# A change to a kernel

A Trainium2 kernel in Tile. Each change is traced through the code before it is run; then its result is given, and at the end why.

## The inputs

From the reference program:

~~~python
D_MODEL = 1024
BATCH = 1
SEQ = 256
DEPTH = 1
SSD_EXPAND = 2
SSD_D_INNER = SSD_EXPAND * D_MODEL
SSD_HEAD_DIM = 64
SSD_N_HEADS = SSD_D_INNER // SSD_HEAD_DIM
SSD_N_GROUPS = 4
SSD_HEADS_PER_GROUP = SSD_N_HEADS // SSD_N_GROUPS
SSD_D_STATE = 128
SSD_CONV_WIDTH = 4
SSD_CONV_DIM = SSD_D_INNER + 2 * SSD_N_GROUPS * SSD_D_STATE
DT_MIN = 0.001
DT_MAX = 0.1
A_MIN = 1.0
A_MAX = 16.0
RET_N_HEADS = 8
RET_QK_HEAD_DIM = D_MODEL // RET_N_HEADS
RET_V_HEAD_DIM = 2 * RET_QK_HEAD_DIM
RET_QK_DIM = RET_N_HEADS * RET_QK_HEAD_DIM
RET_V_DIM = RET_N_HEADS * RET_V_HEAD_DIM
ROPE_BASE = 10000.0
MAX_POS_OFFSET = 4096
CHUNK = 128
FFN_DIM = 2816
FFN_RESIDUAL_WEIGHT = 0.5
N_MOD = 9
EPS = 1e-6
MIX_IN_SIZES = (SSD_D_INNER, SSD_CONV_DIM, SSD_N_HEADS, RET_QK_DIM, RET_QK_DIM,
                RET_V_DIM, RET_V_DIM, D_MODEL, D_MODEL)
MIX_IN_DIM = sum(MIX_IN_SIZES)
kernel_name = "hybrid_ssd_retention_macaron_adaln"
~~~

The reference program's inputs, by name, type and shape:

~~~text
x: float32 [1, 256, 1024]
c: float32 [1, 1024]
positions: int32 [1, 256]
ada_w: float32 [1, 1024, 9216]
ada_b: float32 [1, 9216]
norm_ffn1_w: float32 [1, 1024]
ffn1_w_in: float32 [1, 1024, 5632]
ffn1_w_out: float32 [1, 2816, 1024]
norm_mix_w: float32 [1, 1024]
mix_w_in: float32 [1, 1024, 13344]
mix_gate_b: float32 [1, 2048]
ssd_conv_w: float32 [1, 4, 3072]
ssd_conv_b: float32 [1, 3072]
ssd_dt_bias: float32 [1, 32]
ssd_a_log: float32 [1, 32]
ssd_d: float32 [1, 32]
ssd_norm_w: float32 [1, 2048]
ret_norm_w: float32 [1, 2048]
w_br_ssd: float32 [1, 2048, 1024]
w_br_ret: float32 [1, 2048, 1024]
mix_w_out: float32 [1, 1024, 1024]
norm_ffn2_w: float32 [1, 1024]
ffn2_w_in: float32 [1, 1024, 5632]
ffn2_w_out: float32 [1, 2816, 1024]
norm_final_w: float32 [1024]
~~~

## The kernel

This version passes the check below. Parts that the changes do not touch are left out, as marked.

~~~python
import math
from contextlib import ExitStack
import contextlib
import numpy as np
import concourse.bacc as bacc
import concourse.bass as bass
import concourse.tile as tile
from concourse import mybir
from concourse._compat import with_exitstack
from concourse.bass_utils import run_bass_kernel_spmd
F32 = mybir.dt.float32
F32R = mybir.dt.float32r
I32 = mybir.dt.int32
AF = mybir.ActivationFunctionType
ALU = mybir.AluOpType
P = 128
T = 256
D = 1024
KD = D // P
FFN = 2816
NF = FFN // P
DI = 2048
NH = 32
EPS = 1e-6
N_MOD = 9
C_Z, C_XS, C_B, C_C, C_DT = 0, 2048, 4096, 4608, 5120
C_Q, C_K, C_V, C_G, C_GS, C_GR = 5152, 6176, 7200, 9248, 11296, 12320
MIX_IN = 13344
V_N1, V_N2, V_N3, V_AB = 0, 8, 16, 24
V_CW, V_CB = 96, 192
V_GB, V_SN, V_RN = 216, 232, 248
V_DS, V_DTB, V_AL = 264, 280, 312
N_VEC = 344
U_ROW = 320
HALVES_AT = {"still": (6, 1056), "alike": (48, 1072)}
K_TRI, K_M = 0, 128
K_INV, K_SGN = 256, 257
N_CONST = 258
H_ID, H_N1, H_AB = KD * T, KD * T + P, KD * T + P + KD
N_HEAD = H_AB + 2 * KD
STAGE_BUFS = 4
HALF_BUFS = 4
SLOTS = 17
WIDE_BUFS = 5
F1 = 8
ORDER = (
# ... lines 47 to 57 left out
def constants():
    c = np.zeros((P, N_CONST), np.float32)
    i = np.arange(P)
    c[:, K_TRI:K_TRI + P] = i[:, None] <= i[None, :]
    c[:, K_M:K_M + P] = 1.0 / D
    c[:, K_INV] = 10000.0 ** (-(i % 64) / 64.0)
    c[:, K_SGN] = np.where(i < 64, -1.0, 1.0)
    lg = np.log1p(-np.exp2(-5.0 - np.arange(8)))
    rel = np.arange(T)[None, :] - i[:, None]
    dm = np.where(rel >= 0, np.exp(lg[:, None, None] * np.maximum(rel, 0)), 0.0) * P ** -0.5
    dm = np.ascontiguousarray(dm.transpose(1, 0, 2).reshape(P, 8 * T)).astype(np.float32)
    return c, dm
@with_exitstack
def layer(ctx: ExitStack, tc: tile.TileContext, a, out, packing):
    nc = tc.nc
    pe, act, dve = nc.tensor, nc.scalar, nc.vector
    cst = ctx.enter_context(tc.tile_pool(name="cst", bufs=1))
    wp = ctx.enter_context(tc.tile_pool(name="wp", bufs=1))
    sp = ctx.enter_context(tc.tile_pool(name="sp", bufs=1))
    dp = ctx.enter_context(tc.tile_pool(name="dp", bufs=1, space=bass.MemoryType.DRAM))
    pp = ctx.enter_context(tc.tile_pool(name="pp", bufs=4, space=bass.MemoryType.PSUM))
    pm = ctx.enter_context(tc.tile_pool(name="pm", bufs=4, space=bass.MemoryType.PSUM))
    for tag, n, bufs in (("am", KD, 2), ("g", KD, 2), ("eb", 4, 1), ("gap", 8, 1)):
        sp.tile([P, n], F32, tag=tag, name=tag, bufs=bufs)
    uid = [0]
    def nm(s):
        uid[0] += 1
        return f"{s}_{uid[0]}"
    def proj_ps():
        return pp.tile([P, 2, T], F32, tag="proj", name=nm("proj"))
    def misc_ps():
        return pm.tile([P, 512], F32, tag="misc", name=nm("misc"))
    def stage():
        return wp.tile([P, 2048], F32, tag="wst", name=nm("wst"), bufs=STAGE_BUFS)
    used = {}
    def fetch(st, w, lay):
        n, at_ = st.shape[1], used.get(w, 0)
        used[w] = at_ + P * n
        packing.append((w, at_, n, lay))
        nc.sync.dma_start(st, a[w][at_:at_ + P * n].rearrange("(p n) -> p n", p=P))
    def load(w, r0, nk, c0, ncol):
        st = stage()[:, :nk * ncol]
        fetch(st, w, lambda m: m[r0:r0 + nk * P, c0:c0 + ncol].reshape(nk, P, ncol)
              .transpose(1, 0, 2))
        return st.rearrange("p (k n) -> p k n", k=nk)
    def weight_halves(kind="still"):
        t = wp.tile([P, 2048 + 64], F32R, tag="wh", name=nm("wh"), bufs=HALF_BUFS)
        return tuple(t[:, at_:at_ + 1024] for at_ in HALVES_AT[kind])
    def half(v, kind="still"):
        nk, n = v.shape[1], v.shape[2]
        hi, lo = weight_halves(kind)
        hi = hi[:, :nk * n].rearrange("p (k n) -> p k n", k=nk)
        lo = lo[:, :nk * n].rearrange("p (k n) -> p k n", k=nk)
        act.copy(hi, v)
        dve.tensor_tensor(lo, v, hi.bitcast(F32), ALU.subtract)
        return hi, lo
    def split_into(hi, lo, src):
        cast = act.copy(hi, src).ins
        return cast, dve.tensor_tensor(lo, src, hi.bitcast(F32), ALU.subtract).ins
    def mm3(o, l, r, first, last, skip=False, turned=False):
        if turned:
            pe.matmul(o, l[1], r[0], start=False, stop=False, skip_group_check=skip)
            pe.matmul(o, l[0], r[0], start=False, stop=False, skip_group_check=skip)
            pe.matmul(o, l[0], r[1], start=False, stop=False, skip_group_check=skip)
            return
        pe.matmul(o, l[0], r[0], start=first, stop=False, skip_group_check=skip)
        pe.matmul(o, l[0], r[1], start=False, stop=False, skip_group_check=skip)
        pe.matmul(o, l[1], r[0], start=False, stop=last, skip_group_check=skip)
    def at(pair, *idx):
        return pair[0][idx], pair[1][idx]
    def wide_at(u, kt):
        return u[2][:, kt, :], u[3][:, kt, :]
    al = slice(None)
    k = cst.tile([P, N_CONST], F32, name="k")
    head = cst.tile([P, N_HEAD], F32, name="head")
    h = head[:, :KD * T].rearrange("p (f t) -> p f t", f=KD)
    ident = head[:, H_ID:H_ID + P]
    triu = k[:, K_TRI:K_TRI + P]
    mean_m = k[:, K_M:K_M + P]
    dve.memset(head[:, :1], 0.0)
    ones = cst.tile([P, P], F32, name="ones")
    dve.memset(ones, 1.0)
    epsc = cst.tile([P, 1], F32, name="epsc")
    dve.memset(epsc, EPS)
    phase = {"load": None, "uses": []}
    def table(name):
        ins = act.preload_act_table_set(name).ins
        for u_ in phase["uses"]:
            tc.add_manual_dep(ins, u_.name, mybir.DependencyInfo(
                mybir.DependencyClass.NoSync, mybir.DependencyReason.DATA), reason="table order")
        phase.update(load=ins, uses=[])
    def lookup(*args, **kw):
        with tc.issue_after(phase["load"]):
            phase["uses"].append(act.activation(*args, **kw).ins)
    col = cst.tile([P, N_VEC], F32, name="col")
    cb = cst.tile([P, D], F32, name="cb")
    raw = cst.tile([P, N_MOD, KD], F32, name="raw")
    modc = cst.tile([P, N_MOD, KD], F32, name="modc")
    rope_c = cst.tile([P, T], F32, name="ropec")
    rope_s = cst.tile([P, T], F32, name="ropes")
    def ada_dots(st, j, f0):
        for i in range(st.shape[1]):
            dve.scalar_tensor_tensor(st[:, i, :], st[:, i, :], 1.0, cb, ALU.mult, ALU.mult,
                                     accum_out=raw[:, j, f0 + i:f0 + i + 1])
    def ada_rows(st, j, f0):
        n = st.shape[1] // D
        fetch(st, "ada_w", lambda m: m[:, j * D + f0 * P:j * D + (f0 + n) * P].T
              .reshape(n, P, D).transpose(1, 0, 2))
        return st.rearrange("p (f k) -> p f k", f=n)
    ada_room = [stage]
    def ada_piece(j, k2):
        ada_dots(ada_rows(ada_room[0](), j, 2 * k2), j, 2 * k2)
        if k2 == KD // 2 - 1:
            dve.tensor_tensor(modc[:, j, :], raw[:, j, :],
                              col[:, V_AB + j * KD:V_AB + (j + 1) * KD], ALU.add)
    ada_todo = [(j, k2) for j in (2, 4, 3, 5, 7, 6, 8) for k2 in range(KD // 2)]
    def ada_next(*which):
        if ada_todo and (not which or ada_todo[0][0] in which):
            ada_piece(*ada_todo.pop(0))
    def rstd(parts, mean):
        ps = misc_ps()
        for i, s in enumerate(parts):
            pe.matmul(ps[:, :T], mean, s, start=i == 0, stop=i == len(parts) - 1)
        rs = sp.tile([P, T], F32, tag="rs", name=nm("rs"), bufs=2)
        t = sp.tile([P, T], F32, tag="rt", name=nm("rt"), bufs=2)
# ... lines 183 to 189 left out
    def new_u():
        full = [sp.tile([P, KD, U_ROW], F32R, tag=n, name=nm(n), bufs=1) for n in ("uh", "ul")]
        return tuple(t[:, :, :T] for t in full) + tuple(t[:, :, :T + 2] for t in full)
    def u_tile(u, f, t, jsh):
        sh = modc[:, jsh, f:f + 1]
        act.activation(u[0][:, f, :], t, AF.Identity, bias=sh)
        dve.scalar_tensor_tensor(u[1][:, f, :], t, sh, u[0][:, f, :].bitcast(F32),
                                 ALU.add, ALU.subtract)
    sums = []
    def square_add(f):
        if f == 0:
            sums[:] = [sp.tile([P, T], F32, tag="ssum", name=nm("ssum"), bufs=1)]
            act.activation(sums[0], h[:, f, :], AF.Square)
            return
        sq = sp.tile([P, T], F32, tag="sq", name=nm("sq"), bufs=2)
        act.activation(sq, h[:, f, :], AF.Square)
        if f < KD - 1:
            dve.tensor_tensor(sums[0], sums[0], sq, ALU.add)
        else:
            sums.append(sq)
    def scale_col(vn, jsc):
        am = sp.tile([P, KD], F32, tag="am", name=nm("am"), bufs=2)
        dve.scalar_tensor_tensor(am, modc[:, jsc, :], 1.0, col[:, vn:vn + KD], ALU.add, ALU.mult)
        return am
    ready = []
    def modulated(ha, u, jsh, w, cols, at_kt=(1, 1), c_next=None):
        rs = []
        ps = early_project(w, cols, u, at_kt, lambda: rs.append(rstd(sums, mean_m)))
        rs = rs[0]
        if c_next is not None:
            st = load(w, 0, KD, c_next, 256)
            ready.append(half(st[:, :, :P]))
        for f in range(KD):
            t = ha(f)
            dve.tensor_tensor(t, t, rs, ALU.mult)
            u_tile(u, f, t, jsh)
        if c_next is not None:
            ready.append(half(st[:, :, P:]))
        b = sp.tile([P, 4], F32, tag="eb", name=nm("eb"), bufs=1)
# ... lines 229 to 232 left out
    def early_project(w, cols, u, at_kt, between):
        sts = [load(w, 0, KD, c0, 256) for c0 in cols]
        ps = [proj_ps().rearrange("p f t -> p (f t)") for _ in range(2)]
        ps += [misc_ps() for _ in range(2)]
        for kh in range(2):
            hv = [half(st[:, 4 * kh:4 * kh + 4, :]) for st in sts]
            for kk in range(4):
                kt = 4 * kh + kk
                for i in range(2):
                    if (kt, i) == at_kt:
                        between()
                    for f in range(2):
                        mm3(ps[2 * i + f][:, :T + 2], at(hv[i], al, kk, slice(f * P, (f + 1) * P)),
                            wide_at(u, kt), kt == 0, kt == KD - 1)
        return ps
    def pair_halves(w, c0):
        st = load(w, 0, KD, c0, 256)
        return [half(st[:, :, f * P:(f + 1) * P]) for f in range(2)]
    def pair_project(w, c0, u, ready=None):
        st = None if ready else load(w, 0, KD, c0, 256)
        ps = proj_ps()
        for f in range(2):
            hv = ready[f] if ready else half(st[:, :, f * P:(f + 1) * P])
            for kt in range(KD):
                mm3(ps[:, f, :], at(hv, al, kt), at(u, al, kt), kt == 0, kt == KD - 1,
                    turned=kt == 4)
        return ps
    def swiglu(fp, pg, pu, ah, alo, f0):
        n = pg.shape[1]
        s = fp.tile([P, 2, T], F32, tag="s", name=nm("s"), bufs=2)[:, :n, :]
        lookup(s, pg, AF.Silu)
        dve.tensor_tensor(s, s, pu, ALU.mult)
        return split_into(ah[:, f0:f0 + n, :], alo[:, f0:f0 + n, :], s)[1]
    def residual(jg, factor, am, ha, u, jsh):
        g = sp.tile([P, KD], F32, tag="g", name=nm("g"), bufs=2)
        dve.tensor_scalar(g, modc[:, jg, :], factor, None, ALU.mult)
        def shift():
            split_into(u[2][:, :, T:], u[3][:, :, T:],
                       modc[:, jsh, :].unsqueeze(2).broadcast_to([P, KD, 2]))
        def done(f, ps):
            if f == KD - 2:
                shift()
            dve.scalar_tensor_tensor(h[:, f, :], ps, g[:, f:f + 1], h[:, f, :], ALU.mult, ALU.add)
            square_add(f)
            act.activation(ha(f), h[:, f, :], AF.Copy, scale=am[:, f:f + 1])
            act.activation(u[0][:, f, :], h[:, f, :], AF.Copy, scale=am[:, f:f + 1])
            dve.tensor_tensor(u[1][:, f, :], ha(f), u[0][:, f, :].bitcast(F32), ALU.subtract)
        return done
    def contract(w, nk, acts, done, each=lambda: None):
        for f2 in range(KD // 2):
            ps = [proj_ps(), proj_ps()]
            for k0 in range(0, nk, 8):
                kn = min(8, nk - k0)
                st = load(w, k0 * P, kn, f2 * 256, 256)
                halved = {}
                last = kn if f2 or nk > 8 else 6
                todo = [(f, range(last)) for f in range(2)] + [(f, range(last, kn)) for f in range(2)]
                for f, kts in todo if last < kn else todo[:2]:
                    if f not in halved:
                        halved[f] = half(st[:, :, f * P:(f + 1) * P])
                    for kt in kts:
                        mm3(ps[f][:, 0, :], at(halved[f], al, kt), acts(k0 + kt),
                            k0 + kt == 0, k0 + kt == nk - 1, turned=kt == 4)
                    if k0 + kn == nk and kn - 1 in kts:
                        done(f2 * 2 + f, ps[f][:, 0, :])
                each()
    w1 = "ffn1_w_in"
    with (tc.tile_pool(name="ep", bufs=1) as ep,
          tc.manual_schedule(engines={e.engine for e in (pe, act, dve, nc.sync)})):
        table("silu_and_others")
        crow = ep.tile([1, D], F32, name="crow")
        nc.sync.dma_start(crow, a["c"])
        for queue, c0, c1 in ((act, 0, 4 * T), (nc.sync, 4 * T, N_HEAD)):
            queue.dma_start(head[:, c0:c1], a["head"][:, c0:c1])
        sts, wst = [], []
        def block(kt):
            ada, w = ep.tile([P, 2 * D], F32, tag="ada", name=nm("ada"), bufs=4), stage()
            def rows(i):
                return ada_rows(ada[:, i * D:(i + 1) * D], 1 - i, kt)
            def cols(*js):
                fetch(w[:, js[0] * F1 * P:(js[-1] + 1) * F1 * P], w1, lambda m: np.stack(
                    [m[kt * P:(kt + 1) * P, j * FFN:j * FFN + F1 * P] for j in js], axis=1))
            scale = rows(0)
            if kt == 1:
                cols(0)
            shift = rows(1)
            for js in ((0,), (1,)) if kt == 0 else ((1,),) if kt == 1 else ((0, 1),):
                cols(*js)
            sts.append((scale, shift))
            wst.append(w.rearrange("p (j n) -> p j n", j=2))
        def warm(n):
            ps = misc_ps()
            for i in range(n):
                pe.matmul(ps[:, :P], ones, ones, start=True, stop=True)
        for kt in range(3):
            block(kt)
        mean1 = ep.tile([P, P], F32, name="mean1")
        dve.memset(mean1, 1.0 / D)
        bn1 = ep.tile([P, KD], F32, name="bn1")
        cps, stat = [misc_ps() for _ in range(2)], misc_ps()
        for q in range(2):
            pe.matmul(cps[q], ones[0:1, :], crow[:, q * 512:(q + 1) * 512], start=True, stop=True)
        for i in range(2):
            f0 = 4 * i
            sq = ep.tile([P, 4, T], F32, tag="sq2", name=nm("sq2"), bufs=2)
# ... lines 338 to 346 left out
            for f in range(2 - i):
                for tt in range(2):
                    pe.matmul(stat[:, tt * P:(tt + 1) * P], sq[:, f, tt * P:(tt + 1) * P], mean1,
                              start=i == f == tt == 0, stop=i == tt == 1, skip_group_check=True)
        warm(1)
        u = new_u()
        am = sp.tile([P, KD], F32, tag="am", name=nm("am"), bufs=2)
        def halves(kt):
            return tuple(zip(*[weight_halves() for _ in range(2)]))
        def highs(kt, hw, j):
            act.copy(hw[0][j], wst[kt][:, j, :])
        def lows(kt, hw, j):
            dve.tensor_tensor(hw[1][j], wst[kt][:, j, :], hw[0][j].bitcast(F32), ALU.subtract)
        def scale_col1(kt):
            act.activation(am[:, kt:kt + 1], raw[:, 1, kt:kt + 1], AF.Identity,
                           bias=bn1[:, kt:kt + 1], scale=head[:, H_N1 + kt:H_N1 + kt + 1])
        def shift_col1(kt):
            act.activation(modc[:, 0, kt:kt + 1], raw[:, 0, kt:kt + 1], AF.Identity,
                           bias=head[:, H_AB + kt:H_AB + kt + 1])
        def normed(kt, rb):
            xn = ep.tile([P, T], F32, tag="xn", name=nm("xn"), bufs=2)
            dve.scalar_tensor_tensor(xn, h[:, kt, :], am[:, kt:kt + 1], rb, ALU.mult, ALU.mult)
            return xn
        def u_high(kt, xn):
            act.activation(u[0][:, kt, :], xn, AF.Identity, bias=modc[:, 0, kt:kt + 1])
        def u_low(kt, xn):
            if kt > 4:
                dve.tensor_tensor(u[1][:, kt, :], xn, u[0][:, kt, :].bitcast(F32), ALU.subtract)
                return
            dve.scalar_tensor_tensor(u[1][:, kt, :], xn, modc[:, 0, kt:kt + 1],
                                     u[0][:, kt, :].bitcast(F32), ALU.add, ALU.subtract)
        def first_mms(kt, hw):
            tiles = [(j, f) for j in range(2) for f in range(F1)]
            if kt == KD - 1:
                tiles.sort(key=lambda jf: jf[1] // 2)
            for w, x in ((0, 0), (0, 1), (1, 0)):
                for j, f in tiles:
                    pe.matmul(banks[f // 2][j][:, f % 2, :], hw[w][j][:, f * P:(f + 1) * P],
                              u[x][:, kt, :], start=kt == w == x == f % 2 == 0,
                              stop=kt == KD - 1 and w == f % 2 == 1, skip_group_check=True)
        ada_dots(sts[0][0], 1, 0)
        r = ep.tile([P, 2], F32, name="r2")
# ... lines 389 to 394 left out
        ps = misc_ps()
        for c in range(2):
            pe.matmul(ps[:, c * P:(c + 1) * P], r[:, c:c + 1].broadcast_to([P, P]), ident,
                      start=True, stop=True)
        warm(3)
# ... lines 400 to 404 left out
        rb = ep.tile([P, T], F32, name="rb")
        act.copy(rb, ps[:, :T])
        table("silu_and_others")
        lows(0, hw, 0)
# ... lines 409 to 412 left out
        for kt in range(KD):
            if kt + 3 < KD:
                block(kt + 3)
            if kt + 1 < KD:
                hw_next = halves(kt + 1)
                ada_dots(sts[kt + 1][0], 1, kt + 1)
                if kt > 3:
                    highs(kt + 1, hw_next, 0)
                    scale_col1(kt + 1)
                    highs(kt + 1, hw_next, 1)
                else:
                    scale_col1(kt + 1)
                    highs(kt + 1, hw_next, 0)
# ... lines 426 to 429 left out
                if kt > 3:
                    act.activation(xn, xn, AF.Identity, bias=modc[:, 0, kt + 1:kt + 2])
                else:
                    highs(kt + 1, hw_next, 1)
                lows(kt + 1, hw_next, 0)
# ... lines 435 to 438 left out
    with tc.tile_pool(name=nm("fp"), bufs=1, reuse_waits="tile") as fp:
        ah = fp.tile([P, NF, T], F32R, name=nm("ah"))
        alo = fp.tile([P, NF, T], F32R, name=nm("al"))
        nT = fp.tile([P, KD, T], F32, name="nT")
        ada_room[0] = lambda: fp.tile([P, 2 * D], F32, tag="ada", name=nm("ada"), bufs=3)
        with tc.manual_schedule(engines={act.engine, dve.engine}):
            ready[:] = pair_halves(w1, F1 * P)
            for p2 in range(3):
                swiglu(fp, banks[p2][0], banks[p2][1], ah, alo, 2 * p2)
        swiglu(fp, banks[3][0], banks[3][1], ah, alo, 6)
        nc.sync.dma_start(col, a["vecs"])
        nc.sync.dma_start(k, a["consts"])
        for p2 in range(4, NF // 2):
            f0 = 2 * p2
            pg = pair_project(w1, f0 * P, u, ready if p2 == 4 else None)
            pu = pair_project(w1, FFN + f0 * P, u)
            swiglu(fp, pg, pu, ah, alo, f0)
            ada_next(2, 4)
            if p2 == 8:
                posi = fp.tile([P, T], I32, name="posi")
                nc.sync.dma_start(posi, a["positions"].broadcast_to([P, T]))
                wk = fp.tile([P, 3, T], F32, name="wk")
                ang, rn, rr = wk[:, 0, :], wk[:, 1, :], wk[:, 2, :]
                dve.tensor_copy(ang, posi)
                dve.tensor_scalar(ang, ang, k[:, K_INV:K_INV + 1], None, ALU.mult)
                c1 = 6.28125
                c2 = float(np.float32(math.floor((2 * math.pi - c1) * 2 ** 20) / 2 ** 20))
                c3 = float(np.float32(2 * math.pi - c1 - c2))
                magic = 1.5 * 2 ** 23
                hpi = float(np.float32(math.pi / 2))
                pi_lo = 3.1415925
                for dst, quarter in ((rope_s, 0.0), (rope_c, 0.25)):
                    dve.tensor_scalar(rn, ang, 1 / (2 * math.pi), quarter, ALU.mult, ALU.add)
                    dve.tensor_scalar(rn, rn, magic, None, ALU.add)
                    dve.tensor_scalar(rn, rn, magic, None, ALU.subtract)
                    dve.scalar_tensor_tensor(rr, rn, -c1, ang, ALU.mult, ALU.add)
                    dve.scalar_tensor_tensor(rr, rn, -c2, rr, ALU.mult, ALU.add)
                    dve.scalar_tensor_tensor(rr, rn, -c3, rr, ALU.mult, ALU.add)
# ... lines 477 to 484 left out
        am = scale_col(V_N2, 4)
        contract("ffn1_w_out", NF, lambda kt: (ah[:, kt, :], alo[:, kt, :]),
                 residual(2, 0.5, am, lambda f: nT[:, f, :], u, 3), lambda: ada_next(3, 5))
        first = modulated(lambda f: nT[:, f, :], u, 3, "mix_w_in", (C_Z, C_Z + 256))
    ada_room[0] = stage
    with tc.tile_pool(name="mx", bufs=1, reuse_waits="tile") as mx:
        def slot(shape, dt=F32, name="s"):
            return mx.tile(shape, dt, tag="slot", name=nm(name), bufs=SLOTS)
        def slot2():
            return slot([P, 4, T], F32R), slot([P, 4, T], F32R)
        def small(shape, tag, bufs=1):
            return mx.tile(shape, F32, tag=tag, name=nm(tag), bufs=bufs)
        def wide(shape, dt=F32):
            return mx.tile(shape, dt, tag="m", name=nm("m"), bufs=WIDE_BUFS)
# ... lines 499 to 502 left out
        rows = dp.tile([2, NH, P], F32, name="rows")
        def conv_pair(f0, dst):
# ... lines 505 to 508 left out
            t = mx.tile([P, 2, T], F32, tag="cv", name=nm("cv"), bufs=2)
            for f in range(2):
                def wc(tap):
                    i = V_CW + tap * 24 + f0 + f
                    return col[:, i:i + 1]
# ... lines 514 to 522 left out
        def need(t):
            if now[0] != t:
                now[0] = t
                table(table_of[t])
# ... lines 527 to 529 left out
        def dt_tile():
            st = load(w_in, 0, KD, C_DT, NH)
            wd = weight_halves()[0][:, :KD * 2 * NH].rearrange("p (k n) -> p k n", k=KD)
            split_into(wd[:, :, :NH], wd[:, :, NH:], st)
            ps = proj_ps()
            for kt in range(KD):
                uh, ul = at(u, al, kt)
                if kt:
                    pe.matmul(ps[:NH, 0, :], wd[:, kt, :NH], ul, start=False, stop=False)
                pe.matmul(ps[:2 * NH, 0, :], wd[:, kt, :], uh, start=kt == 0, stop=kt == KD - 1)
                if not kt:
                    pe.matmul(ps[:NH, 0, :], wd[:, kt, :NH], ul, start=False, stop=False)
            work = wide([P, 12, NH])
            both, ahead = work[:2 * NH, 10], work[:, 11]
            dve.tensor_tensor(both, ident[:2 * NH, :NH], ident[:2 * NH, NH:2 * NH], ALU.add)
            dtr = wide([2 * NH, T])
            act.copy(dtr, ps[:2 * NH, 0, :])
            dt_parts.append((work, both, ahead, dtr))
        def dt_steps(work, both, ahead, dtr):
            need("e")
            ps = misc_ps()
            for c in range(2):
                pe.matmul(ps[:, c * NH:(c + 1) * NH], dtr[:, c * P:(c + 1) * P], both,
                          start=True, stop=True)
            v, e, s1, s2, pl = (work[:, 2 * i:2 * i + 2] for i in range(5))
# ... lines 555 to 572 left out
        def conv(p2):
            need("s")
            if p2 < 8:
                if p2 % 2 == 0:
                    xs[p2 // 2] = slot([P, 4, T])
                dst = xs[p2 // 2]
            else:
                dst = bT if p2 < 10 else cT
            conv_pair(2 * p2, dst[:, p2 % 2 * 2:p2 % 2 * 2 + 2, :])
        def silu_half(key, c0, p2):
            need("s")
            if p2 == 0:
                zs[key] = slot([P, 4, T])
            if key == ("z", 0):
                for f in range(4):
                    lookup(zs[key][:, f, :], first[f][0], AF.Silu, bias=first[f][1])
                return
            ps = pair_project(w_in, c0 + p2 * 256, u)
            lookup(zs[key][:, 2 * p2:2 * p2 + 2, :], ps, AF.Silu)
            if key == ("z", 2):
                zs_last[0] = phase["uses"][-1]
# ... lines 594 to 596 left out
        def bc_products():
            cbm = slot([P, 4, 2, P])
            for g2 in range(2):
                ps = misc_ps()
                for gg in range(2):
                    g = g2 * 2 + gg
                    pe.matmul(ps[:, gg * T:(gg + 1) * T], bT[:, g, :P], cT[:, g, :],
                              start=True, stop=True)
                ps = ps.rearrange("p (g c l) -> p g c l", g=2, c=2)
                dve.tensor_tensor(cbm[:, g2 * 2:g2 * 2 + 2, 0, :], ps[:, :, 0, :],
                                  triu.unsqueeze(1).broadcast_to([P, 2, P]), ALU.mult)
                act.copy(ahead[:, g2 * 2:g2 * 2 + 2, :], ps[:, :, 1, :])
            ps = misc_ps()
            for g in range(4):
                pe.matmul(ps[:, g * P:(g + 1) * P], bT[:, g, P:], cT[:, g, P:],
                          start=True, stop=True)
            dve.tensor_tensor(cbm[:, :, 1, :], ps.rearrange("p (g l) -> p g l", g=4),
                              triu.unsqueeze(1).broadcast_to([P, 4, P]), ALU.mult)
            cbs.append(cbm)
        ones_r = mx.tile([P, P], F32R, tag="onesr", name="onesr", bufs=1)
        def decays():
            act.copy(ones_r, ones)
            ps = misc_ps()
            for c in range(2):
                pe.matmul(ps[:, c * NH:(c + 1) * NH], triu, av[:, c, :], start=True, stop=True)
            dve.tensor_copy(cs, ps[:, :64].rearrange("p (c h) -> p c h", c=2))
            ps = misc_ps()
            pe.matmul(ps[:, :NH], ones, av[:, 0, :], start=True, stop=True)
            dve.tensor_tensor(dend, ps[:, :NH], cs[:, 0, :], ALU.subtract)
            ps = misc_ps()
            for c in range(2):
                pe.matmul(ps[:NH, c * P:(c + 1) * P], av[:, c, :], triu, start=True, stop=True)
            rw = wide([NH, T])
            dve.tensor_copy(rw, ps[:NH, :T])
            nc.gpsimd.dma_start(rows.rearrange("c h l -> h c l"),
                                rw.rearrange("h (c l) -> h c l", c=2))
        turned, merged, zs_last, summed, squared = {}, [None], [None], {}, {}
        def behind(ins):
            return tc.issue_after(ins) if ins else contextlib.nullcontext()
        def ssd_turn(g):
            xd = slot([P, 2, 512])
            blocks = xd.rearrange("p c (b n) -> p (c b) n", b=4)
            with behind(merged[0] if g == 2 else None):
                dve.transpose(blocks.rearrange("p b (f q) -> p b f q", f=4),
                              xs[g].rearrange("p f (b t) -> p b f t", b=8))
            xD = dp.tile([8, 32, 512], F32, name=nm("xD"))
            for i in range(4):
                nc.gpsimd.dma_start(xD[:, :, i * P:(i + 1) * P].rearrange("b t n -> t b n"),
                                    blocks[32 * i:32 * i + 32])
            nc.gpsimd.dma_start(xd, xD.rearrange("(c b) t n -> (b t) c n", c=2))
            turned[g] = xd
        def ssd_states(g):
            st, xd = turned.pop(g), slot([P, 2, 512])
            for c in range(2):
                to = xd[:, c, :].rearrange("p (f h i q) -> p h i f q", h=2, i=2, f=4)
# ... lines 652 to 661 left out
        def mask_rows(g):
            ec = small([P, 512], "ec", 2)
            m = [wide([P, 8, P]) for _ in range(2)]
            masks[g] = ec, m
            for c in range(2):
                nc.gpsimd.dma_start(m[c], rows[c:c + 1, 8 * g:8 * g + 8, :].broadcast_to([P, 8, P]))
            for hh in range(2):
                src = rows[1:2, 8 * g:8 * g + 8, :].rearrange("o (i two) l -> two o i l", two=2)[hh]
                nc.gpsimd.dma_start(ec[hh * 64:hh * 64 + 64, :].rearrange("p (i l) -> p i l", i=4),
                                    src.broadcast_to([64, 4, P]))
        def ssd_masks(g, c):
# ... lines 673 to 676 left out
            for hl in range(8):
                hd = 8 * g + hl
                with behind((squared[2] if c else zs_last[0]) if g == 3 else None):
                    act.activation(m[c][:, hl, :], m[c][:, hl, :], AF.Relu,
                                   bias=cs[:, c, hd:hd + 1], scale=-1.0)
# ... lines 682 to 684 left out
        def mask_scores(g):
            for c in range(2):
                with behind(summed.get(g - 1) if g < 3 else None):
                    dve.tensor_tensor(masks[g][1][c], masks[g][1][c],
                                      cbs[0][:, g, c, :].unsqueeze(1).broadcast_to([P, 8, P]),
                                      ALU.mult)
        def ssd_back(g):
            (xd, xe), (ec, m) = states.pop(g), masks.pop(g)
            for f2 in range(2):
                py = misc_ps()
                for f in range(2):
                    for hh in range(2):
                        hl = (f2 * 2 + f) * 2 + hh
                        for c in range(2):
                            pe.matmul(py[hh * 64:hh * 64 + 64, f * T + c * P:f * T + (c + 1) * P],
                                      xd[:, c, hl * 64:hl * 64 + 64], m[c][:, hl, :],
                                      start=True, stop=True)
# ... lines 702 to 707 left out
            for f in range(4):
                pe.matmul(po[:, f * P:(f + 1) * P], xe[:, f * P:(f + 1) * P], ahead[:, g, :],
                          start=True, stop=True)
            dve.tensor_tensor(ec, ec, po, ALU.mult)
# ... lines 712 to 714 left out
        def mean_halves(n, s):
            hi, lo = (mx.tile([P, T], F32R, tag=t, name=nm(t), bufs=1) for t in ("sqh", "sql"))
            cast = act.activation(hi, s, AF.Copy, scale=1.0 / n).ins
            low = dve.scalar_tensor_tensor(lo, s, 1.0 / n, hi.bitcast(F32), ALU.mult, ALU.subtract)
            return (hi, lo), cast, low.ins
        def norm_a(g):
            y, sz = xs[g], zs["z", g]
            dve.tensor_tensor(y, y, sz, ALU.mult)
            squared[g] = act.activation(sz, y, AF.Square).ins
            dve.tensor_tensor(sz[:, 0:2, :], sz[:, 0:2, :], sz[:, 2:4, :], ALU.add)
            dve.tensor_tensor(sz[:, 0, :], sz[:, 0, :], sz[:, 1, :], ALU.add)
            halves["s", g], _, summed[g] = mean_halves(512, sz[:, 0, :])
        def norm_b(g):
            need("e")
            y = xs.pop(g)
            zs.pop(("z", g))
            rs = rstd(halves.pop(("s", g)), ones_r)
            for f in range(4):
                i = V_SN + 4 * g + f
                dve.scalar_tensor_tensor(y[:, f, :], y[:, f, :], col[:, i:i + 1], rs,
                                         ALU.mult, ALU.mult)
            hl = slot2()
            split_into(hl[0], hl[1], y)
            hls["s", g] = hl
        totals, gates = {}, {}
        def branch(n, w, g, q):
            if g == 0 and q == 0:
                totals[n] = [slot([P, 4, T]) for _ in range(2)]
            hl, dst = hls[n, g], totals[n][q]
# ... lines 744 to 746 left out
            for f2 in range(2):
                hv = half(st[:, :, f2 * 256:(f2 + 1) * 256])
                ps = proj_ps()
                for f in range(2):
                    for kt in range(4):
                        mm3(ps[:, f, :], at(hv, al, kt, slice(f * P, (f + 1) * P)),
                            at(hl, al, kt), kt == 0, kt == 3)
                r = dst[:, f2 * 2:f2 * 2 + 2, :]
                if g == 0:
                    act.copy(r, ps)
                else:
                    dve.tensor_tensor(r, r, ps, ALU.add)
        def gate_tile(n, c0, vb, p2, func):
            if p2 == 0:
                gates[n] = [slot([P, 4, T]) for _ in range(2)]
            ps = pair_project(w_in, c0 + p2 * 256, u)
            if func == AF.Sigmoid:
                need("g")
            for f in range(2):
                i = p2 * 2 + f
                (lookup if func == AF.Sigmoid else act.activation)(
                    gates[n][i // 4][:, i % 4, :], ps[:, f, :], func,
                    bias=col[:, vb + i:vb + i + 1])
        def gate_ssd():
            need("g")
            for q in range(2):
                lookup(gates["s"][q], gates["s"][q], AF.Sigmoid)
                dve.tensor_tensor(totals["s"][q], totals["s"][q], gates["s"][q], ALU.mult)
        vn, v_ps = [], []
        def v_tile(p2):
# ... lines 777 to 781 left out
            for c in range(2):
                ps = v_ps[c].rearrange("p d t -> p (d t)")
                for kt in range(k0, k0 + 4):
                    mm3(ps, at(u, al, kt, slice(c * P, (c + 1) * P)),
                        at(hv[kt % 4 // 2], al, kt % 2), kt == 0, kt == KD - 1)
            if k0:
                vn.append(slot([P, 2, 2, T]))
                for c in range(2):
                    act.copy(vn[-1][:, :, c, :], v_ps[c])
        def rotary(c0, dst):
            ps = pair_project(w_in, c0, u)
            t = mx.tile([P, 2, T], F32, tag="cv", name=nm("rt"), bufs=2)
            for lo_, hi_ in ((0, 64), (64, 0)):
                act.copy(t[lo_:lo_ + 64], ps[hi_:hi_ + 64])
            dve.tensor_tensor(t, t, rope_s.unsqueeze(1).broadcast_to([P, 2, T]), ALU.mult)
            dve.tensor_tensor(dst, ps, rope_c.unsqueeze(1).broadcast_to([P, 2, T]), ALU.mult)
            dve.tensor_tensor(dst, dst, t, ALU.add)
        qk = {}
        def rope_pair(n, c0, g):
            if g % 2 == 0:
                qk[n, g // 2] = slot([P, 4, T])
            rotary(c0 + g * 256, qk[n, g // 2][:, (g % 2) * 2:(g % 2) * 2 + 2, :])
        dms, scs, pys = {}, {}, {}
        def ret_scores(hd):
            if hd % 2 == 0:
                dm = small([P, 512], ("xe", "st", "bn", "ec")[hd // 2], 2 if hd == 6 else 1)
                nc.sync.dma_start(dm, a["dmask"][:, hd * T:(hd + 2) * T])
                dms[hd // 2] = dm.rearrange("p (h t) -> p h t", h=2)
            dmask = dms[hd // 2]
            q, kk = qk["q", hd // 4][:, hd % 4, :], qk["k", hd // 4][:, hd % 4, :]
            ps = misc_ps()
            pe.matmul(ps[:, :T], kk[:, :P], q, start=True, stop=True)
            pe.matmul(ps[:, T:T + P], kk[:, P:], q[:, P:], start=True, stop=True)
            sc = wide([P, T + P])
            dve.tensor_tensor(sc[:, :T], ps[:, :T], dmask[:, hd % 2, :], ALU.mult)
            dve.tensor_tensor(sc[:, T:], ps[:, T:T + P], dmask[:, hd % 2, :P], ALU.mult)
            scs[hd] = sc
        def ret_values(hd):
            sc, v = scs.pop(hd), vn[hd // 2][:, hd % 2]
            py = misc_ps().rearrange("p (e t) -> p e t", e=2)
            for eh in range(2):
                es = slice(eh * P, (eh + 1) * P)
                pe.matmul(py[:, eh, :], v[:, 0, es], sc[:, :T], start=True, stop=False)
                pe.matmul(py[:, eh, P:], v[:, 1, es], sc[:, T:], start=False, stop=True)
            sq = mx.tile([P, 2, T], F32, tag="cv", name=nm("rsq"), bufs=2)
            act.activation(sq, py, AF.Square)
# ... lines 828 to 832 left out
        def ret_norm(hd):
# ... lines 834 to 845 left out
            hl = hls["r", hp]
            split_into(hl[0][:, r, :], hl[1][:, r, :], y)
        steps = {
            "dt": dt_tile, "conv": conv, "decays": decays, "bc": bc_products,
# ... lines 850 to 860 left out
        }
        for step in ORDER.split():
            name, *args = step.split(".")
            steps[name](*map(int, args))
        tot_s, tot_r, gate_r = totals["s"], totals["r"], gates["r"]
        mh = [slot2() for _ in range(2)]
        for q in range(2):
            for p2 in range(2):
# ... lines 869 to 871 left out
                dve.tensor_tensor(t, t, tot_s[q][:, r, :], ALU.add)
                cast, _ = split_into(mh[q][0][:, r, :], mh[q][1][:, r, :], t)
        phase["uses"].append(cast)
        while ada_todo[0][0] == 7:
            ada_next()
        table("natural_log_exp_and_others")
        am = scale_col(V_N3, 7)
        hA = [slot([P, 4, T]) for _ in range(2)]
        def ha(f):
            return hA[f // 4][:, f % 4, :]
        contract("mix_w_out", 8, lambda kt: at(mh[kt // 4], al, kt % 4),
                 residual(5, 1.0, am, ha, u, 6), lambda: ada_next(6))
        ready.clear()
        first = modulated(ha, u, 6, "ffn2_w_in", (0, FFN), (2, 0), 256)
    table("silu_and_others")
    with tc.tile_pool(name=nm("fp"), bufs=1, reuse_waits="tile") as fp:
        ah, alo = (fp.tile([P, NF, T], F32R, name=nm(name)) for name in ("ah", "al"))
        w1 = "ffn2_w_in"
        hN = fp.tile([P, 2, D], F32, name="hN")
        gb = fp.tile([P, D], F32, name="gb")
        wf = fp.tile([P, D], F32, name="wf")
        for p2 in range(NF // 2):
            if p2 == 0:
                s = fp.tile([P, 2, T], F32, tag="s", name=nm("s"), bufs=2)
                for f in range(2):
                    lookup(s[:, f, :], first[f][0], AF.Silu, bias=first[f][1])
                    dve.scalar_tensor_tensor(s[:, f, :], first[2 + f][0], first[2 + f][1],
                                             s[:, f, :], ALU.add, ALU.mult)
                split_into(ah[:, 0:2, :], alo[:, 0:2, :], s)
            else:
                pg = pair_project(w1, p2 * 256, u, ready if p2 == 1 else None)
                pu = pair_project(w1, FFN + p2 * 256, u)
                low = swiglu(fp, pg, pu, ah, alo, 2 * p2)
            if p2 > 1:
                ada_next()
            if p2 == 6:
                hT = fp.tile([P, 8, 2 * P], F32, name="hT")
                hD = dp.tile([8, 32, D], F32, name="hD")
                with tc.issue_after(low):
                    for tt in range(2):
                        dve.transpose(
                            hT[:, 4 * tt:4 * tt + 4].rearrange("p j (f t) -> p j f t", f=KD),
                            h[:, :, tt * P:(tt + 1) * P].rearrange("p f (j t) -> p j f t", j=4))
                for i in range(4):
                    nc.gpsimd.dma_start(hD[:, :, i * 256:(i + 1) * 256].rearrange("b t n -> t b n"),
                                        hT[32 * i:32 * i + 32])
                nc.gpsimd.dma_start(hN, hD.rearrange("(c j) t n -> (j t) c n", c=2))
            if p2 == 1:
                nc.sync.dma_start(wf, a["norm_final_w"].broadcast_to([P, D]))
            if p2 == 6:
                g = sp.tile([P, KD], F32, tag="g", name=nm("g"), bufs=2)
                dve.tensor_scalar(g, modc[:, 8, :], 0.5, None, ALU.mult)
                grow = dp.tile([4, KD, 32], F32, name="grow")
                for i in range(4):
                    nc.gpsimd.dma_start(grow[i].rearrange("f p -> p f"), g[32 * i:32 * i + 32, :])
                nc.gpsimd.dma_start(gb, grow.rearrange("i f p -> (i f p)").unsqueeze(0)
                                    .broadcast_to([P, D]))
        table("sqrt_and_others")
        ss = fp.tile([P, 2, 4], F32, name="ss6")
        def gated(tt, ps, c0, n, i):
            cs_ = slice(c0, c0 + n)
            t = fp.tile([P, 512], F32, tag="t", name=nm("t"), bufs=2)[:, :n]
            o = hN[:, tt, cs_]
            if i == 0:
                dve.tensor_tensor(t, ps, gb[:, cs_], ALU.mult)
                ps = t
            dve.tensor_tensor(t, o, ps, ALU.add)
            q = fp.tile([P, 512], F32, tag="q", name=nm("q"), bufs=1)[:, :n]
            act.activation(q, t, AF.Square, accum_out=ss[:, tt, i:i + 1])
            dve.tensor_tensor(o, t, wf[:, cs_], ALU.mult)
        for bi in range(2):
            c0, per, split = bi * 512, 4, NF - 6 if bi else NF
            ps = [proj_ps().rearrange("p f t -> p (f t)") for _ in range(2)]
            hvs = []
            def product(o, tt, kt, part, first, last):
                mm3(o, at((ah, alo), al, kt, slice(tt * P, (tt + 1) * P)),
                    at(hvs[kt // 2], al, kt % 2, part), first, last)
            for k0 in range(0, NF, per):
                kn = min(per, NF - k0)
                st = load("ffn2_w_out", k0 * P, kn, c0, 512)
                if bi:
                    dve.tensor_tensor(st, st, gb[:, 512:].unsqueeze(1).broadcast_to([P, kn, 512]),
                                      ALU.mult)
                hvs += [half(st[:, k2:k2 + 2, :], "alike") for k2 in range(0, kn, 2)]
                for kt in range(k0, min(k0 + kn, split)):
                    for tt in range(2):
                        product(ps[tt], tt, kt, al, kt == 0, kt == (split if tt else NF) - 1)
            if not bi:
                for tt in range(2):
                    gated(tt, ps[tt], 0, 512, 0)
        dve.tensor_tensor(hN[:, 1, 512:], hN[:, 1, 512:], ps[1], ALU.add)
        for tt, q in ((0, None), (1, 0), (1, 1)):
            part = al if q is None else slice(q * T, (q + 1) * T)
            o = ps[0] if q is None else proj_ps()[:, 0, :]
            for kt in range(split, NF):
                product(o, tt, kt, part, q is not None and kt == split, kt == NF - 1)
            gated(tt, o, 512 + (q or 0) * T, 512 if q is None else T, 1 + (q or 0))
            if q == 0:
                s3 = ss[:, tt, 3:4]
                dve.tensor_tensor(s3, ss[:, tt, 0:1], ss[:, tt, 1:2], ALU.add)
                dve.tensor_scalar(s3, s3, 1.0 / D, EPS, ALU.mult, ALU.add)
                continue
            if q is None:
                dve.tensor_scalar(ss[:, 0, 3:4], ss[:, 0, 0:1], 1.0 / D, EPS, ALU.mult, ALU.add)
            r = ss[:, tt, 1 + (q or 0):2 + (q or 0)]
            lookup(r, r, AF.Sqrt, bias=ss[:, tt, 3:4], scale=1.0 / D)
            dve.reciprocal(r, r)
            rows = slice(tt * P, (tt + 1) * P)
            lo_, up = hN[:, tt, :384], hN[:, tt, 384:]
            if tt == 0:
                act.activation(hN[:, 0, :], hN[:, 0, :], AF.Copy, scale=r)
                nc.sync.dma_start(out[rows, :], hN[:, 0, :])
            else:
                dve.tensor_scalar(up, up, r, None, ALU.mult)
                nc.sync.dma_start(out[rows, 384:], up)
                act.activation(lo_, lo_, AF.Copy, scale=r)
                act.dma_start(out[rows, :384], lo_)
_SHAPES = {
    "positions": (1, T), "ada_w": (D, N_MOD * D), "ffn1_w_in": (D, 2 * FFN),
    "ffn1_w_out": (FFN, D), "mix_w_in": (D, MIX_IN), "w_br_ssd": (DI, D), "w_br_ret": (DI, D),
    "mix_w_out": (D, D), "ffn2_w_in": (D, 2 * FFN), "ffn2_w_out": (FFN, D),
    "norm_final_w": (1, D), "c": (1, D),
}
_BLOCKED = ("ada_w", "ffn1_w_in", "ffn1_w_out", "mix_w_in", "w_br_ssd", "w_br_ret", "mix_w_out",
            "ffn2_w_in", "ffn2_w_out")
_VECS = ("norm_ffn1_w", "norm_mix_w", "norm_ffn2_w", "ada_b", "ssd_conv_w", "ssd_conv_b",
         "mix_gate_b", "ssd_norm_w", "ret_norm_w")
def kernel(**inputs):
    nc = bacc.Bacc("TRN2", target_bir_lowering=False, num_devices=1,
                   dynamic_dma_scratch_size=8192)
    arrays, aps = {}, {}
    consts, dmask = constants()
    given = {n: np.ascontiguousarray(np.asarray(inputs[n]).reshape(s)) for n, s in _SHAPES.items()}
    block, lane = np.arange(D) // P, np.arange(D) % P
    order = lane // 32 * 256 + block * 32 + lane % 32
    for n in ("ffn1_w_in", "mix_w_in", "ffn2_w_in"):
        given[n] = given[n][order]
    for n in ("ffn1_w_out", "mix_w_out"):
        given[n] = given[n][:, order]
    given["ada_w"] = given["ada_w"].reshape(D, N_MOD, D)[:, :, order].reshape(D, N_MOD * D)
    flat = {n: np.asarray(inputs[n]) for n in _VECS}
    for n in ("norm_ffn1_w", "norm_mix_w", "norm_ffn2_w", "ada_b"):
        flat[n] = flat[n].reshape(-1, D)[:, order]
    vecs = [flat[n].reshape(-1, P) for n in _VECS]
    d = np.repeat(np.asarray(inputs["ssd_d"]).reshape(NH // 2, 2).T, 64, axis=0)
    rows = [np.broadcast_to(np.asarray(inputs[n]).reshape(1, NH), (P, NH))
            for n in ("ssd_dt_bias", "ssd_a_log")]
    given["vecs"] = np.ascontiguousarray(np.concatenate([np.concatenate(vecs).T, d, *rows], axis=1))
    given["consts"], given["dmask"] = consts, dmask
    x = np.asarray(inputs["x"]).reshape(T, D)[:, order].reshape(T, KD, P).transpose(2, 1, 0).reshape(P, KD * T)
    given["head"] = np.ascontiguousarray(np.concatenate(
        [x, np.eye(P, dtype=np.float32), given["vecs"][:, V_N1:V_N1 + KD],
         given["vecs"][:, V_AB:V_AB + 2 * KD]], axis=1))
    for name, v in given.items():
        arrays[f"in_{name}_dram"] = v
        shape = (v.size,) if name in _BLOCKED else v.shape
        aps[name] = nc.dram_tensor(f"in_{name}_dram", shape, mybir.dt.from_np(v.dtype),
                                   kind="ExternalInput").ap()
    out = nc.dram_tensor("out_0_dram", (T, D), F32, kind="ExternalOutput").ap()
    with tile.TileContext(nc) as tc:
        packing = []
        layer(tc, aps, out, packing)
    for name in _BLOCKED:
        arrays[f"in_{name}_dram"] = np.concatenate(
            [np.ascontiguousarray(lay(given[name])).reshape(P * n)
             for w, at_, n, lay in packing if w == name])
        assert arrays[f"in_{name}_dram"].size == given[name].size
    r = run_bass_kernel_spmd(nc, [arrays], core_ids=[0])
    return r.results[0]["out_0_dram"].reshape(1, T, D)
~~~

## The check

Each version is built for the chip and then run in the instruction-level simulator with its race detector on. The run must end, and the outputs must be finite and agree with the reference within bounds. A version can fail by a data race, a semaphore race, a deadlock, NaN or inf, wrong values, a read of memory that it has not written, or a refusal by the build. The simulator fills memory that was never written with NaN and refuses most reads of bytes that still belong to an earlier tile. Tile gives a tile its slot at its first write; tiles of one tag take their slots in the order in which the code first writes them, while other ready work may be reordered; a deadlock over slots is found when the kernel is built. The race detector takes semaphore waits and drains, with what follows from them, as order. Queue order serves between TensorE's matmuls and transposes, except in the row-tile case below; on another engine it does not order a compute instruction's write after an earlier compute instruction's read, whatever the distance. It also counts as data races, when nothing orders them, two engines on one PSUM bank and 32-partition quadrant, reads included; two matmuls from different row tiles of one tiling mode into one bank and quadrant; and two Pool instructions in which different Q7 cores both read or both write the same 16 partitions, the cores being counted from each operand's start partition. A wait on an engine's compute instruction covers its earlier compute instructions. Most reads of SBUF or PSUM bytes last written under another tensor's name are refused, padding included.

## Change 1, to the kernel above

~~~diff
--- before.py
+++ after.py
@@ -928,6 +928,9 @@
                                     .broadcast_to([P, D]))
         table("sqrt_and_others")
         ss = fp.tile([P, 2, 4], F32, name="ss6")
+        ident_r = fp.tile([P, P], F32R, name="identr")
+        act.copy(ident_r, ident)
+        rest = [fp.tile([P, T], F32R, name=n) for n in ("resth", "restl")]
         def gated(tt, ps, c0, n, i):
             cs_ = slice(c0, c0 + n)
             t = fp.tile([P, 512], F32, tag="t", name=nm("t"), bufs=2)[:, :n]
@@ -935,7 +938,10 @@
             if i == 0:
                 dve.tensor_tensor(t, ps, gb[:, cs_], ALU.mult)
                 ps = t
-            dve.tensor_tensor(t, o, ps, ALU.add)
+            if i == 2:
+                t = ps
+            else:
+                dve.tensor_tensor(t, o, ps, ALU.add)
             q = fp.tile([P, 512], F32, tag="q", name=nm("q"), bufs=1)[:, :n]
             act.activation(q, t, AF.Square, accum_out=ss[:, tt, i:i + 1])
             dve.tensor_tensor(o, t, wf[:, cs_], ALU.mult)
@@ -943,9 +949,9 @@
             c0, per, split = bi * 512, 4, NF - 6 if bi else NF
             ps = [proj_ps().rearrange("p f t -> p (f t)") for _ in range(2)]
             hvs = []
-            def product(o, tt, kt, part, first, last):
+            def product(o, tt, kt, part, first, last, turned=False):
                 mm3(o, at((ah, alo), al, kt, slice(tt * P, (tt + 1) * P)),
-                    at(hvs[kt // 2], al, kt % 2, part), first, last)
+                    at(hvs[kt // 2], al, kt % 2, part), first, last, turned=turned)
             for k0 in range(0, NF, per):
                 kn = min(per, NF - k0)
                 st = load("ffn2_w_out", k0 * P, kn, c0, 512)
@@ -960,11 +966,16 @@
                 for tt in range(2):
                     gated(tt, ps[tt], 0, 512, 0)
         dve.tensor_tensor(hN[:, 1, 512:], hN[:, 1, 512:], ps[1], ALU.add)
+        split_into(*rest, hN[:, 1, 512 + T:])
         for tt, q in ((0, None), (1, 0), (1, 1)):
             part = al if q is None else slice(q * T, (q + 1) * T)
             o = ps[0] if q is None else proj_ps()[:, 0, :]
+            if q == 1:
+                for i, r in enumerate(rest):
+                    pe.matmul(o, ident_r, r, start=i == 0, stop=False)
             for kt in range(split, NF):
-                product(o, tt, kt, part, q is not None and kt == split, kt == NF - 1)
+                product(o, tt, kt, part, q == 0 and kt == split, kt == NF - 1,
+                        turned=q is not None and kt == split + 1)
             gated(tt, o, 512 + (q or 0) * T, 512 if q is None else T, 1 + (q or 0))
             if q == 0:
                 s3 = ss[:, tt, 3:4]
@@ -977,13 +988,14 @@
             lookup(r, r, AF.Sqrt, bias=ss[:, tt, 3:4], scale=1.0 / D)
             dve.reciprocal(r, r)
             rows = slice(tt * P, (tt + 1) * P)
-            lo_, up = hN[:, tt, :384], hN[:, tt, 384:]
+            lo_, mid, up = hN[:, tt, :384], hN[:, tt, 384:704], hN[:, tt, 704:]
             if tt == 0:
                 act.activation(hN[:, 0, :], hN[:, 0, :], AF.Copy, scale=r)
                 nc.sync.dma_start(out[rows, :], hN[:, 0, :])
             else:
-                dve.tensor_scalar(up, up, r, None, ALU.mult)
-                nc.sync.dma_start(out[rows, 384:], up)
+                for piece, c0, c1 in ((mid, 384, 704), (up, 704, D)):
+                    dve.tensor_scalar(piece, piece, r, None, ALU.mult)
+                    nc.sync.dma_start(out[rows, c0:c1], piece)
                 act.activation(lo_, lo_, AF.Copy, scale=r)
                 act.dma_start(out[rows, :384], lo_)
 _SHAPES = {
~~~

### Trace

1. The hunks in the diff's order.
 - Hunk 1 adds three F32R tiles in the second `fp` pool: `identr` [128,128], and `resth` and `restl` [128,256]. It also adds `act.copy(ident_r, ident)`.
 - Hunk 2: in `gated`, `i == 2` uses PSUM `ps` as `t` instead of `o + ps`.
 - Hunk 3: `product` takes `turned` and hands it to `mm3`.
 - Hunk 4 adds `split_into(*rest, hN[:, 1, 512 + T:])`, puts two identity matmuls into `o` for `q == 1`, and changes `first` and `turned`.
 - Hunk 5 cuts columns 384 to 1024 of the last rows into `mid` (384:704) and `up` (704:1024), with one DVE scale and one sync DMA each.

2. Which `gated` calls have `i == 2`? In the `bi` loop, `gated(tt, ps[tt], 0, 512, 0)` gives 0. In the last loop the argument is `1 + (q or 0)`: (0,None) gives 1, (1,0) gives 1, (1,1) gives 2. Only the last trip takes the new branch, with c0 = 768 and n = 256.

3. Is the sum still right for columns 768 to 1023 of token half 1? Before, `t` was hN plus the products of kt 16..21, where hN already held the residual `h` plus `ps[1]` (kt 0..15). Now `dve.tensor_tensor(hN[:, 1, 512:], hN[:, 1, 512:], ps[1], ALU.add)` runs first, and then `split_into(*rest, hN[:, 1, 512 + T:])` splits columns 768..1023 into hi and lo. The matmul computes lhsT.T @ rhs. With the identity as lhsT, the two matmuls put hi and lo into `o`. Products of kt 16..21 follow in the same group. Weights for these columns were multiplied by `gb[:, 512:]` when loaded, so the residual and the products are on the same scale. The total equals the earlier one up to the rounding of lo.

4. Accumulation flags, trip by trip.
 - (0,None): `q == 0` is False, so `first` stays False; `o = ps[0]` was started at kt 0 of the earlier loop, and its last product there had stop only at kt 21, which comes here. `turned` is False.
 - (1,0): kt 16 has `first` True. At kt 17 `turned` is True and gives three matmuls with start and stop False. At kt 21 the third matmul carries stop.
 - (1,1): identity i=0 has start True, i=1 start False, kt 16 has `first` False, kt 17 is turned, and kt 21 stops.
 Could the turned trip lose a start or a stop? kt 17 is neither first nor last, so neither flag was due on it.

5. PSUM slots: `proj_ps()` is one bank, four buffers. In `bi == 1`, `ps` takes two, (1,0) one, (1,1) one. The group in the (1,1) bank is the only one there, so its start clears nobody's bits. All operands span 128 partitions, so there is a single row tile.

6. Do two engines meet on that bank? For `i == 2` the lines `act.activation(q, t, AF.Square, accum_out=...)` and `dve.tensor_tensor(o, t, wf[:, cs_], ALU.mult)` now both read PSUM with no dependency of data between them. The Trainium skill's PSUM page counts a ScalarE read together with a VectorE read of one bank and quadrant as a collision. Both accesses go through one Tile tensor, and Tile's bank tracker serializes any same-bank pair of two engines within a tensor, reads included. `rotary` has the same shape: `act.copy(t[...], ps[...])` beside `dve.tensor_tensor(dst, ps, ...)`. The pair is therefore ordered.

7. Legality of the operands. The multiply has one PSUM input (`t`) and one from SBUF (`wf`), within the limit of one PSUM tensor for VectorE. ScalarE may read PSUM. `ident_r` and `rest` are F32R on both matmul sides, written by ACT or DVE with F32R output, as `act.copy(ones_r, ones)` and `mean_halves` write theirs. The moving size is 256 and the output is 1 KiB of one bank. 1.0 and 0.0 survive the F32R rounding. `hi.bitcast(F32)` on a whole tile also occurs in `split_into(hl[0], hl[1], y)`.

8. Who writes each new name before its first read? `ident_r` is written whole by `act.copy`. Its source `ident` is columns 2048..2175 of `head`, filled by the DMA in the second piece (4T to N_HEAD) and living in `cst` throughout. `resth` and `restl` are written whole, 256 columns from 256 (768:1024). Their names differ, so they do not share a slot, as with `ah` and `alo`.

9. Can hN be overwritten too early? `split_into` reads columns 768:1024. The (1,0) `gated` writes 512:768, and the (1,1) one writes 768:1024 after reading `o`, which itself depends on the identity matmuls and so on both reads. Tile also tracks the write after read across ACT and DVE.

10. What of the unused `t`? For `i == 2` the tag-"t" tile is made and never written. A tile gets its slot at its first write, so no slot is taken; it is also the last of its tag. The opening `sp.tile([P, n], F32, tag=tag, ...)` tiles are likewise never written, so such tiles are accepted.

11. Does the new PE order close a cycle? The identity matmuls wait for `rest`, which waits for the DVE addition of `ps[1]`, which waits for kt 15 products, all earlier in code. The three `hvs` for kt 16..21 occupy three of four "wh" buffers and `rest` uses none of them. No wait points forward.

12. Rebound names. `for i, r in enumerate(rest)` leaves `r` as `restl`, and `r = ss[:, tt, 2:3]` replaces it before `lookup`. The inner `for piece, c0, c1` rebinds `c0` on the final trip only, after `gated`. The packing lambdas called later use `load`'s own parameter `c0`, so the host layout is untouched.

13. The output: 0:384 by the ACT queue, 384:704 and 704:1024 by sync, disjoint and complete. `mid` reads 384:512 (from i = 0) and 512:704 (from i = 1), `up` reads 704:768 (i = 1) and 768:1024 (i = 2), all written by `gated`. `r` is ready before both scales. Each DMA waits through Tile for its own piece.

14. Space: growth is 512 + 2048 = 2560 bytes per partition. The second `fp` pool's printed tiles come to about 79,900 bytes, against about 86,000 in the first `fp` pool on the same base, so the growth stays below a size already fitted.

15. ACT tables: the added copies and Square are filler functions in every set, so their place around `table("sqrt_and_others")` does not matter. The only `lookup`s there are the two Sqrts, unchanged.

16. Weighing: nothing followed leads to a failure. The riskiest new access is the double read of the (1,1) PSUM bank by ACT and DVE in `gated`; it is closed by both being reads of one Tile tensor, whose same-bank pairs Tile serializes. The left-out functions are not touched by the change. The forecast is that the version passes.

Verdict before the run: it passes the check (chance of passing: 92 in 100).

### Result

The version passed the check. It also gave the right result on a Trainium2 chip.

## Why change 1 passed

A near version deadlocked:

~~~text
DeadlockException: Deadlock detected!
Tile rest_8927 (needed by I-9270, InstTensorTensor from kernel.py::116) is waiting for a slot of tag 'rest' (without tag= or offset=, a tile's tag is its name) of pool 'fp_784' (bufs=1); all of that tag's slots are held by rest_8926.
If the tiles on a line above must be live at the same time, raise bufs= for their tag or give some of them another tag.
  line 1043, in kernel: with tile.TileContext(nc) as tc:
~~~

From that version to this one:

~~~diff
--- before.py
+++ after.py
@@ -931,5 +931,5 @@
         ident_r = fp.tile([P, P], F32R, name="identr")
         act.copy(ident_r, ident)
-        rest = [fp.tile([P, T], F32R, name="rest") for _ in range(2)]
+        rest = [fp.tile([P, T], F32R, name=n) for n in ("resth", "restl")]
         def gated(tt, ps, c0, n, i):
             cs_ = slice(c0, c0 + n)
~~~

The place most easily broken is the pair of residual halves. `split_into(*rest, hN[:, 1, 512 + T:])` runs `act.copy(hi, src)` and then writes `lo` with a subtraction that reads `hi`. Both are read again later by the identity matmuls, `pe.matmul(o, ident_r, r, ...)`. So the two tiles must be live together.

The `fp` pool has `bufs=1`, and without `tag=` a tile's tag is its name. In this version `name=n` over `("resth", "restl")` gives two tags, so each tile has its own slot.

The near version named both tiles `rest`. Its message says that `rest_8927`, needed by I-9270, an InstTensorTensor, waits for a slot held by `rest_8926`. I-9270 is likely the subtraction in `split_into`: it must write the second tile, yet it also reads the first, whose slot cannot be released before that read and the later matmul. The deciding rule, one slot per tag with `bufs=1`, is stated in the message.

The sum itself holds: hi plus lo restore the residual, `start=i == 0` opens the bank once, and `q == 0 and kt == split` keeps kt 16 from opening it again. The ACT and DVE reads of that bank in `gated` go through one tile, and Tile serializes them.

The trace in hindsight. The forecast was right. Step 8 decided it: "Their names differ, so they do not share a slot" is exactly what the near version lacked. Steps 3 and 4 cover the sum and its flags, step 6 the bank shared by ACT and DVE. The recounts agree: 2560 bytes of growth, about 79,900 bytes against about 86,000, three `hvs` for kt 16..21, turned at kt 17. Step 15 rests partly on a guess: the Trainium skill's ScalarE page names relu, copy, identity and abs as fillers in every set, not Square. The pass settles the doubts about the unwritten `t` tile and about space; the chip run gave the right result.

To carry over. When a change makes several tiles in a comprehension from a `bufs=1` pool, check that each tile that must be live with another has its own tag (without `tag=`, its name), or that `bufs=` is raised for their tag, above all where one instruction reads the first while writing the second.
